# A change to a kernel

A Trainium2 kernel in raw Bass. Each change is traced through the code before it is run; then its result is given, and at the end why.

## The inputs

From the reference program:

~~~python
D_MODEL = 1024
BATCH = 1
SEQ = 512
DEPTH = 1
N_MIXERS = 2
EPS = 1e-6
POOL_WINDOWS = (2, 4, 8, 16)
POOL_GROUPS = 4
POOL_GC = D_MODEL // POOL_GROUPS
MLSTM_HEADS = 8
MLSTM_DV = D_MODEL // MLSTM_HEADS
MLSTM_DQK = MLSTM_DV // 2
QK_W = MLSTM_HEADS * MLSTM_DQK
V_W = MLSTM_HEADS * MLSTM_DV
IN_W = 2 * QK_W + 2 * V_W + 2 * MLSTM_HEADS
CONV_K = 4
CHUNK = 64
N_GROUPS = 4
EXPERTS_PER_GROUP = 4
N_EXPERTS = N_GROUPS * EXPERTS_PER_GROUP
TOP_K = 2
D_FF_EXPERT = D_MODEL // 2
N_POOL = (DEPTH + N_MIXERS - 1) // N_MIXERS
N_MLSTM = DEPTH // N_MIXERS
kernel_name = "hybrid_pool_mlstm_hmoe"
_drawn_inputs = setup_inputs
def setup_inputs(seed: int = 0) -> dict:
    key = jax.random.key(seed)
    ks = jax.random.split(key, 20)
    D = D_MODEL
    f32 = jnp.float32
    nrm = lambda k, shape, s: jax.random.normal(k, shape, f32) * s
    b_f = (jnp.tile(jnp.linspace(3.0, 6.0, MLSTM_HEADS, dtype=f32)[None], (N_MLSTM, 1))
           + nrm(ks[8], (N_MLSTM, MLSTM_HEADS), 0.1))
    return {
        "x": nrm(ks[0], (BATCH, SEQ, D), 1.0),
        "mix_norm": 1.0 + nrm(ks[1], (DEPTH, D), 0.02),
        "pool_w": nrm(ks[2], (N_POOL, POOL_GROUPS, POOL_GC, POOL_GC), POOL_GC ** -0.5),
        "pool_scale": 1.0 + nrm(ks[3], (N_POOL, D), 0.02),
        "w_in": nrm(ks[4], (N_MLSTM, D, IN_W), D ** -0.5),
        "conv_w": nrm(ks[5], (N_MLSTM, CONV_K, 2 * QK_W), CONV_K ** -0.5),
        "conv_b": nrm(ks[6], (N_MLSTM, 2 * QK_W), 0.01),
        "gate_bias_i": nrm(ks[7], (N_MLSTM, MLSTM_HEADS), 0.01),
        "gate_bias_f": b_f,
        "head_norm": 1.0 + nrm(ks[9], (N_MLSTM, V_W), 0.02),
        "w_out": nrm(ks[10], (N_MLSTM, V_W, D), V_W ** -0.5),
        "ffn_norm": 1.0 + nrm(ks[11], (DEPTH, D), 0.02),
        "w_group_router": nrm(ks[12], (DEPTH, D, N_GROUPS), D ** -0.5),
        "b_group_router": nrm(ks[13], (DEPTH, N_GROUPS), 0.01),
        "w_expert_router": nrm(ks[14], (DEPTH, D, N_EXPERTS), D ** -0.5),
        "b_expert_router": nrm(ks[15], (DEPTH, N_EXPERTS), 0.01),
        "w_gate": nrm(ks[16], (DEPTH, N_EXPERTS, D, D_FF_EXPERT), D ** -0.5),
        "w_up": nrm(ks[17], (DEPTH, N_EXPERTS, D, D_FF_EXPERT), D ** -0.5),
        "w_down": nrm(ks[18], (DEPTH, N_EXPERTS, D_FF_EXPERT, D), D_FF_EXPERT ** -0.5),
        "final_norm": 1.0 + nrm(ks[19], (D,), 0.02),
    }
def setup_inputs(seed=0):
    import zlib
    import numpy as np
    out = dict(_drawn_inputs(seed))
    spreads = {}
    factors = {'b_group_router': 7.232,
     'b_expert_router': 19.464,
     'final_norm': 8.014,
     'pool_scale': 3.102,
     'ffn_norm': 3.166}
    for name, (base, spread) in spreads.items():
        noise = np.random.default_rng([zlib.crc32(name.encode()), seed]).standard_normal(out[name].shape)
        drawn = base * np.exp(spread * noise) if base else spread * noise
        out[name] = __import__('jax').numpy.asarray(drawn.astype(out[name].dtype))
    for name, factor in factors.items():
        out[name] = (out[name] * factor).astype(out[name].dtype)
    return out
~~~

## The kernel

This version passes the check below. Parts that the changes do not touch are left out, as marked.

~~~python
from contextlib import ExitStack
import numpy as np
import concourse.bass as bass
from concourse import mybir
F32 = mybir.dt.float32
F32R = mybir.dt.float32r
F16 = mybir.dt.float16
I32 = mybir.dt.int32
ALU = mybir.AluOpType
ACT = mybir.ActivationFunctionType
AX = mybir.AxisListType
P = 128
EPS = 1e-6
WINDOWS = (2, 4, 8, 16)
TOP_K = 2
FAR = 1e30
FAR_ROW = 2048
BAND_NOW, BAND_PREV, BAND_FIRST, BANDS = 0, 4, 8, 12
IDENT, BEFORE, ONES, SLOT = 0, 1, 2, 3
VEC = 4 * P
DESC, TILE_NO, PAIR, TOKEN = VEC, VEC + 16, VEC + 24, VEC + 28
CONSTS = VEC + 32
def shape_constants(E, T):
# ... lines 24 to 31 left out
    c = np.zeros((P, CONSTS), np.float32)
    for n, block in ((IDENT, s == t), (BEFORE, s < t), (ONES, s >= 0), (SLOT, t)):
        c[:, n * P:(n + 1) * P] = block
    c[:, DESC:DESC + E] = E - np.arange(E)
    c[:, TILE_NO:TILE_NO + 8] = np.arange(8)
    for i in range(T // P):
        c[:, PAIR + i] = TOP_K * (i * P + np.arange(P)) - FAR_ROW
        c[:, TOKEN + i] = i * P + np.arange(P) - FAR_ROW
    return bands.reshape(P, BANDS * P), c
def build(nc, x, x_t, router, pool_w, pool_scale, ffn_norm, w_gate, w_up, w_down, final_norm, bands, consts,
          out, G):
    T, D = x.shape
    E, _, F = w_gate.shape
    EPG = E // G
    NT, ND, NF = T // P, D // P, F // P
    GC = D // len(WINDOWS)
    CPG = GC // P
    HALF = D // 2
    NR = G + E
    W = ND * F
    CHUNKS = 4
    C = W // CHUNKS
    BUFS = 4
    STEP = 3 * CHUNKS
    OV = TOP_K * T // P - 1
    assert E % 2 == 0 and NF * D == W and HALF == 512 and F == 512 and CPG == 2 and C == 2 * F == D
    LAST_BANK = 2
    DVE_HOTS = 6
    STEP0_HOTS = 12
    assert TOP_K * T <= FAR_ROW // 2 and BUFS == CHUNKS
    rows_dram = nc.dram_tensor("normed_rows", (T, D), F32, kind="Internal").ap()
    parts = nc.dram_tensor("expert_parts", (TOP_K * T, D), F32, kind="Internal").ap()
    with ExitStack() as ctx:
        def sb(name, shape, dt=F32):
            return ctx.enter_context(nc.sbuf_tensor(name, shape, dt))
        def sem(name):
            return ctx.enter_context(nc.semaphore(name))
        bank = [ctx.enter_context(nc.psum_tensor(f"bank{i}", [P, 512], F32)) for i in range(8)]
        raw = sb("raw", [P, 2, 3, W])
# ... lines 71 to 75 left out
        x_lo = sb("x_lo", [P, ND, P], F32R)
        sil = sb("sil", [P, F])
        act = sb("act", [P, F])
        act_hi = sb("act_hi", [P, NF, P], F32R)
        act_lo = sb("act_lo", [P, NF, P], F32R)
# ... lines 81 to 88 left out
        L = sb("L", [P, NT, NR])
# ... lines 90 to 93 left out
        oh = sb("oh", [P, TOP_K, NT, E])
        mask = sb("mask", [P, NT + 1, E], F16)
        pos = sb("pos", [P, 2, NT, E])
        value = sb("value", [P, NT, E, 2], F16)
        onehot = sb("onehot", [P, E, NT, P], F16)
        slots = sb("slots", [P, E, 2], I32)
        oslots = sb("oslots", [P, 2], I32)
        wk = sb("wk", [P, TOP_K, NT])
        w_last = sb("w_last", [P, TOP_K, NT])
        weighted = sb("weighted", [P, NT, P])
        weighted_T = sb("weighted_T", [P, NT, P])
# ... lines 105 to 127 left out
        wr = small[:, 2 * ND + NR:].rearrange("p (j n) -> p j n", j=ND)
        def block_of(n):
            return cst[:, n * P:(n + 1) * P]
        ident = block_of(IDENT)
# ... lines 132 to 140 left out
        w_loaded = [[[sem(f"w{m}_loaded{s}_{a}") for a in range(2)] for m in "gud"] for s in range(2)]
# ... lines 142 to 172 left out
        gx_loaded = [sem(f"gx_loaded{s}") for s in range(2)]
        yrow_free = sem("yrow_free")
        hi_ready = sem("hi_ready")
        lo_ready = sem("lo_ready")
        used = sem("used")
        xT_psum = sem("xT_psum")
        x_hi_ready = sem("x_hi_ready")
        x_lo_ready = sem("x_lo_ready")
        sil_ready = sem("sil_ready")
        act_ready = sem("act_ready")
        actT_psum = sem("actT_psum")
        act_hi_ready = sem("act_hi_ready")
        act_lo_ready = sem("act_lo_ready")
        y_ready = sem("y_ready")
# ... lines 187 to 196 left out
        weighted_ready = sem("weighted_ready")
        weighted_psum = sem("weighted_psum")
        weighted_T_ready = sem("weighted_T_ready")
# ... lines 200 to 206 left out
        block = ctx.enter_context(nc.Block())
        def chunks_before(e):
            return e * STEP - CHUNKS
        GATE, UP, DOWN = range(3)
        def weights(e, m):
            return (w_gate, w_up, w_down)[m][e].rearrange("(j p) n -> p j n", p=P)
        def raw_at(s, m):
            return raw[:, s, m, :].rearrange("p (j n) -> p j n", j=(ND, ND, NF)[m])
        def raw_chunk(s, m, c):
            return raw[:, s, m, c * C:(c + 1) * C]
        def halves(t):
            return [t[:, 4 * b:4 * b + 4, :] for b in range(2)]
        def bank4(n):
            return bank[n][:, :].rearrange("p (j t) -> p j t", j=4)
        @block.sync
        def _(sp):
            def load_pool_w(a):
                half = slice(a * (ND // 2), (a + 1) * (ND // 2))
                sp.dma_start(wp[:, half, :], pool_w[2 * a:2 * a + 2].rearrange("g (c p) d -> p (g c) d", p=P))\
                    .then_inc(pool_w_loaded[a], 16)
            def load_xT(i):
                sp.dma_start(xT[:, i], x_t[:, i]).then_inc(xT_loaded[i], 16)
# ... lines 229 to 236 left out
            def load(e, s, m, a):
                k = (ND, ND, NF)[m] // 2
                sp.dma_start(raw_at(s, m)[:, a * k:(a + 1) * k], weights(e, m)[:, a * k:(a + 1) * k])\
                    .then_inc(w_loaded[s][m][a], 16)
            def load_both(e, s, m):
                load(e, s, m, 0)
                load(e, s, m, 1)
# ... lines 244 to 246 left out
            sp.wait_ge(band_lo_ready, 1)
            load_both(0, 0, DOWN)
            sp.wait_ge(rows_stored, 16 * NT)
            load_both(1, 1, UP)
            sp.wait_ge(gx_loaded[0], 16)
            load_both(1, 1, GATE)
            load_both(1, 1, DOWN)
            def reload(e, s, m, chunks, third_before):
                for a in range(2):
                    sp.wait_ge(lo_ready, chunks + 2 * a + 2)
                    sp.wait_ge(*third_before[a])
                    load(e, s, m, a)
            reload(2, 0, GATE, 0, ((w_loaded[1][GATE][1], 16), (w_loaded[1][DOWN][0], 16)))
            reload(2, 0, UP, CHUNKS, ((w_loaded[1][DOWN][1], 16), (w_loaded[0][GATE][0], 32)))
            def reload_step(e, s, turn, turn_before, turn_two_before):
                n = e * STEP - (2 * STEP + CHUNKS)
                same, other = w_loaded[s], w_loaded[1 - s]
                reload(e, s, GATE, n, ((other[UP][1], turn_before), (same[DOWN][0], turn_two_before)))
                reload(e, s, UP, n + CHUNKS, ((same[DOWN][1], turn_two_before), (same[GATE][0], turn)))
                reload(e - 1, 1 - s, DOWN, n + 2 * CHUNKS, ((same[GATE][1], turn), (same[UP][0], turn)))
            with sp.Fori(1, E // 2 - 1) as it:
                turns = [sp.to_reg(it * 16 + 16 * n) for n in range(3)]
                reload_step(it * 2 + 1, 1, turns[1], turns[1], turns[0])
                reload_step(it * 2 + 2, 0, turns[2], turns[1], turns[1])
            reload_step(E - 1, 1, 8 * E, 8 * E, 8 * E - 16)
            reload(E - 1, 1, DOWN, chunks_before(E - 2) + 2 * CHUNKS,
                   ((w_loaded[1][UP][1], 8 * E), (w_loaded[0][DOWN][0], 8 * E)))
            sp.wait_ge(over_ready, 1)
            n_over = sp.value_load(over[0:1, 0:1], min_val=0, max_val=T)
            with sp.If(n_over > 0):
                sp.wait_ge(o_plan, 1)
                for j in range(OV):
                    e = sp.value_load(expert_no[0:1, j:j + 1], min_val=0, max_val=E - 1)
                    if j:
                        sp.wait_ge(o_pe, 5 * j)
                    for m in range(3):
                        sp.dma_start(raw_at(0, m), weights(e, m)).then_inc(o_w_loaded, 16)
                sp.wait_ge(o_stored, 16 * OV)
            sp.nop()
            sp.wait_ge(lo_ready, chunks_before(E - 1) + 3 * CHUNKS)
            sp.dma_start(fnorm, final_norm.partition_broadcast(P)).then_inc(fnorm_loaded, 16)
            sp.wait_ge(zeros_stored, 16)
            sp.wait_ge(y_stored, 16 * (E - 1))
            for i in range(NT):
                sp.dma_start(part[:, i], parts[i * TOP_K * P:(i + 1) * TOP_K * P, :]
                             .rearrange("(p k) d -> p k d", k=TOP_K)).then_inc(part_loaded[i], 16)
            for i in range(NT):
                sp.wait_ge(out_ready, i + 1)
                sp.dma_start(out[i * P:(i + 1) * P, :], h[:, i, :]).then_inc(out_stored, 16)
            sp.wait_ge(out_stored, 16 * NT)
        @block.gpsimd
        def _(pool):
# ... lines 299 to 309 left out
            def gather(index, parity, done):
                return pool.indirect_dma_start(gx[:, parity, :], None, rows_dram, bass.IndirectOffsetOnAxis(index, 0),
                                               bounds_check=T - 1, oob_is_err=False).then_inc(done, 16)
            def scatter(index, parity, done):
                pool.indirect_dma_start(parts, bass.IndirectOffsetOnAxis(index, 0), yrow[:, parity, :], None,
                                        bounds_check=TOP_K * T - 1, oob_is_err=False).then_inc(done, 16)
            def store_results(e):
                pool.wait_ge(y_ready, 2 * e + 2)
                scatter(slots[:, e, 0:1], e % 2, y_stored)
            pool.wait_ge(slots_ready, 1)
            gather(slots[:, 0, 1:2], 0, gx_loaded[0])
            def one_hots(experts):
                for e in experts:
                    for i in range(NT):
                        ins = pool.tensor_scalar(onehot[:, e, i, :], block_of(SLOT), pos[:, 1, i, e:e + 1],
                                                 None, ALU.is_equal)
                    ins.then_inc(pool_onehot_ready, 1)
            one_hots(range(DVE_HOTS, DVE_HOTS + 1))
            pool.wait_ge(slots_ready, 2)
            gather(slots[:, 1, 1:2], 1, gx_loaded[1])
            one_hots(range(DVE_HOTS + 1, DVE_HOTS + 3))
            pool.wait_ge(xT_psum, 2)
            gather(slots[:, 2, 1:2], 0, gx_loaded[0])
            one_hots(range(DVE_HOTS + 3, E))
            for e in range(E):
                if e < E - 3:
                    pool.wait_ge(xT_psum, 2 * (e + 2))
                    gather(slots[:, e + 3, 1:2], (e + 3) % 2, gx_loaded[(e + 3) % 2])
                if e == 1:
# ... lines 339 to 361 left out
        def _(actv):
            actv.dma_start(pscale, pool_scale.partition_broadcast(P)).then_inc(pscale_loaded, 16)
            for i in range(NT):
                actv.dma_start(h[:, i, :], x[i * P:(i + 1) * P, :]).then_inc(x_loaded[i], 16)
            def load_table(turn, function):
                actv.activation(table_out[:, turn:turn + 1], table_in[:, :], function)
            actv.wait_ge(table_in_cleared, 1)
            load_table(0, ACT.Sqrt)
            actv.wait_ge(gx_cleared, 1)
            def square(n, i):
                if n + i:
                    actv.wait_ge(squared, n * NT + i)
                actv.activation(gx[:, 0, :], h[:, i, :], ACT.Square, accum_out=ss[:, n, i:i + 1]).then_inc(squared, 1)
            def square_root(turn, n, cols):
                actv.wait_ge(inv_ready, turn)
                actv.activation(root[:, n, cols], inv[:, n, cols], ACT.Sqrt).then_inc(root_ready, 1)
            def norm_z(i):
                actv.wait_ge(z_psum, i + 1)
                for b in range(2):
                    cols = slice(b * HALF, (b + 1) * HALF)
                    actv.activation(z_hi[:, i, cols], bank[2 * i + b][:, :], ACT.Copy,
                                    scale=rstd[:, 0, i:i + 1]).then_inc(z_hi_ready, 1)
            def copy_hT(i):
                for b in range(2):
                    actv.wait_ge(hT_psum, 2 * i + b + 1)
                    actv.activation(hT[:, i, 4 * b:4 * b + 4, :], bank4(4 + b), ACT.Copy).then_inc(hT_ready, 1)
            def square_h(i):
                actv.wait_ge(h_ready, i + 1)
                square(1, i)
            def square_x(i):
                actv.wait_ge(x_loaded[i], 16)
                square(0, i)
# ... lines 394 to 403 left out
            actv.activation(band_now_prev[:, :, :], band_raw[:, BAND_NOW:BAND_FIRST], ACT.Copy)
            actv.activation(band_first, band_raw[:, BAND_FIRST:BANDS], ACT.Copy).then_inc(band_hi_ready, 1)
            actv.wait_ge(rstd_ready, 2)
            norm_z(2)
            norm_z(3)
            actv.wait_ge(consts_loaded, 16)
            actv.activation(count_by[:, :, :], cst[:, BEFORE * P:(ONES + 1) * P].rearrange("p (n t) -> p n t", n=2),
                            ACT.Copy).then_inc(count_by_ready, 1)
            square_h(0)
            copy_hT(0)
# ... lines 414 to 424 left out
            actv.activation(gcol[:, 7], gcol[:, 6], ACT.Exp).then_inc(exp_ready, 1)
            load_table(1, ACT.Silu)
            actv.wait_ge(logits_done, 1)
            def round_chunks(m, s, turn, first_chunk, wait=True, chunks=range(CHUNKS)):
                for c in chunks:
                    if c % 2 == 0:
                        actv.wait_ge(w_loaded[s][m][c // 2], turn)
                    if wait:
                        actv.wait_ge(used, first_chunk + (c + 1 - BUFS))
                    actv.activation(w_hi[:, c, :], raw_chunk(s, m, c), ACT.Copy).then_inc(hi_ready, 1)
            def rows_high(e):
                for b, dst in enumerate(halves(x_hi)):
                    actv.wait_ge(xT_psum, e * 2 + (b + 1))
                    actv.activation(dst, bank4(2 + b), ACT.Copy).then_inc(x_hi_ready, 1)
            def act_high(e):
                actv.wait_ge(actT_psum, e + 1)
                actv.activation(act_hi[:, :, :], bank4(4), ACT.Copy).then_inc(act_hi_ready, 1)
            def results(e, parity, first_bank=5):
                actv.wait_ge(yrow_free, e + 1)
                for b in range(2):
                    actv.activation(yrow[:, parity, b * HALF:(b + 1) * HALF], bank[first_bank + b][:, :], ACT.Copy)\
                        .then_inc(y_ready, 1)
            def step(e, s, turn, turn_before, first=False, second=False, last=False):
                n = 0 if first else chunks_before(e)
                round_chunks(GATE, s, turn, n, wait=not first)
                if not first:
                    if not second:
                        results(e - 2, s)
                    act_high(e - 1)
                round_chunks(UP, s, turn, n + CHUNKS)
                if not first:
                    actv.wait_ge(act_ready, e)
                actv.activation(sil[:, :], bank[0][:, :], ACT.Silu).then_inc(sil_ready, 1)
                if not first:
                    round_chunks(DOWN, 1 - s, turn_before, n + 2 * CHUNKS)
                if not last:
                    rows_high(e + 1)
            rows_high(0)
            step(0, 0, 16, None, first=True)
            step(1, 1, 16, 16, second=True)
            with actv.Fori(1, E // 2 - 1) as it:
                step(it * 2, 0, it * 16 + 16, it * 16)
                step(it * 2 + 1, 1, it * 16 + 16, it * 16 + 16)
            step(E - 2, 0, 8 * E, 8 * E - 16)
            actv.wait_ge(weighted_psum, 1)
            actv.activation(weighted_T[:, :, :], bank4(7), ACT.Copy).then_inc(weighted_T_ready, 1)
            step(E - 1, 1, 8 * E, 8 * E, last=True)
            round_chunks(DOWN, 1, 8 * E, chunks_before(E), chunks=range(CHUNKS // 2))
            act_high(E - 1)
            results(E - 2, 0)
            round_chunks(DOWN, 1, 8 * E, chunks_before(E), chunks=range(CHUNKS // 2, CHUNKS))
            actv.wait_ge(used, chunks_before(E) + CHUNKS)
            results(E - 1, 1, LAST_BANK)
            actv.wait_ge(over_ready, 1)
            n_over = actv.value_load(over[0:1, 0:1], min_val=0, max_val=T)
            with actv.If(n_over > 0):
                actv.wait_ge(yrow_free, E + 1)
                with actv.Fori(0, OV) as j:
                    actv.wait_ge(o_pe, j * 5 + 3)
                    actv.activation(sil[:, :], bank[0][:, :], ACT.Silu).then_inc(o_act, 1)
                    actv.wait_ge(o_pe, j * 5 + 4)
                    actv.activation(oactT, bank4(4), ACT.Copy).then_inc(o_act, 1)
                    actv.wait_ge(o_pe, j * 5 + 5)
                    for b in range(2):
                        actv.activation(yrow[:, 0, b * HALF:(b + 1) * HALF], bank[5 + b][:, :], ACT.Copy)\
                            .then_inc(o_act, 1)
            actv.nop()
# ... lines 492 to 497 left out
        def _(v):
            steps = {"dve": 0, "o_dve_plan": 0}
            def chain(ins, own="dve"):
                done = dve if own == "dve" else o_dve_plan
                steps[own] += 1
                ins.then_inc(done, 1)
                v.wait_ge(done, steps[own])
            def rsqrt_mean(turn, n, cols):
                v.wait_ge(squared, n * NT + cols.stop)
                chain(v.tensor_scalar(ms[:, n, cols], ss[:, n, cols], 1.0 / D, EPS, ALU.mult, ALU.add))
                v.reciprocal(inv[:, n, cols], ms[:, n, cols]).then_inc(inv_ready, 1)
                v.wait_ge(root_ready, turn)
                chain(v.tensor_tensor(newton[:, n, cols], root[:, n, cols], root[:, n, cols], ALU.mult))
                chain(v.tensor_tensor(newton[:, n, cols], newton[:, n, cols], ms[:, n, cols], ALU.mult))
                chain(v.tensor_scalar(newton[:, n, cols], newton[:, n, cols], -0.5, 1.5, ALU.mult, ALU.add))
                return v.tensor_tensor(rstd[:, n, cols], newton[:, n, cols], root[:, n, cols], ALU.mult)
            def rest(dst, src, high):
                return v.tensor_tensor(dst, src, high.bitcast(F32), ALU.subtract)
            v.wait_ge(small_loaded, 16)
            v.wait_ge(pscale_loaded, 16)
            for j in range(ND):
# ... lines 519 to 521 left out
                v.scalar_tensor_tensor(wp[:, j, :], wp[:, j, :], mixn[:, j:j + 1], pscale[:, g * GC:(g + 1) * GC],
                                       ALU.mult, ALU.mult).then_inc(wp_ready, 1)
            def z_low(i):
                for b in range(2):
                    v.wait_ge(z_hi_ready, 2 * i + b + 1)
                    cols = slice(b * HALF, (b + 1) * HALF)
                    v.scalar_tensor_tensor(z_lo[:, i, cols], bank[2 * i + b][:, :], rstd[:, 0, i:i + 1],
                                           z_hi[:, i, cols].bitcast(F32), ALU.mult, ALU.subtract)\
                        .then_inc(z_lo_ready, 1)
            def add_mixed(i):
                v.wait_ge(mix_done, i + 1)
                for b in range(2):
                    cols = slice(b * HALF, (b + 1) * HALF)
                    ins = v.tensor_tensor(h[:, i, cols], bank[2 * (i % 2) + b][:, :], h[:, i, cols], ALU.add)
                ins.then_inc(h_ready, 1)
            def norm_rows(i):
                v.scalar_tensor_tensor(rows[:, i, :], h[:, i, :], rstd[:, 1, i:i + 1], ffnb, ALU.mult, ALU.mult)\
                    .then_inc(r_ready, 1)
# ... lines 540 to 548 left out
            z_low(3)
            v.tensor_tensor(wr, wr, ffnn.unsqueeze(2).to_broadcast([P, ND, NR]), ALU.mult).then_inc(wr_ready, 1)
            v.memset(mask[:, NT, :], 0.0)
            add_mixed(0)
# ... lines 553 to 567 left out
            def wide(col, n):
                return col.unsqueeze(2).to_broadcast([P, NT, n])
            def first_largest(vals, n, top, tmp, one_hot, rank):
                chain(v.tensor_tensor(tmp, vals, wide(top, n), ALU.is_equal))
                chain(v.tensor_tensor(tmp, tmp, cst[:, DESC + E - n:DESC + E].unsqueeze(1)
                                      .to_broadcast([P, NT, n]), ALU.mult))
                chain(v.tensor_reduce(rank, tmp, AX.X, ALU.max))
                chain(v.tensor_tensor(one_hot, tmp, wide(rank, n), ALU.is_equal))
# ... lines 576 to 588 left out
            first_largest(em[:, 1], E, gcol[:, 4], etmp[:, 1], oh[:, 1], gcol[:, 5])
            v.tensor_tensor(mask[:, 0:NT, :], oh[:, 0], oh[:, 1], ALU.add).then_inc(mask_ready, 1)
            v.tensor_tensor(gcol[:, 6], gcol[:, 4], gcol[:, 2], ALU.subtract).then_inc(diff_ready, 1)
            v.tensor_tensor(value[:, :, :, 0], oh[:, 1], wide(cst[:, PAIR:PAIR + NT], E), ALU.add)
            chain(v.tensor_copy(value[:, :, :, 1], wide(cst[:, TOKEN:TOKEN + NT], E)))
            v.wait_ge(pos_done, 1)
            chain(v.scalar_tensor_tensor(pos[:, 0], bank[1][:, 0:NT * E].rearrange("p (i e) -> p i e", i=NT), 1.0,
                                         mask[:, 0:NT, :], ALU.add, ALU.mult))
            chain(v.tensor_scalar(pos[:, 1], pos[:, 0], -1.0, None, ALU.add))
            def one_hots(experts):
                for e in experts:
                    for i in range(NT):
                        ins = v.tensor_scalar(onehot[:, e, i, :], block_of(SLOT), pos[:, 1, i, e:e + 1], None,
                                              ALU.is_equal)
                    ins.then_inc(onehot_ready, 1)
            one_hots(range(2))
            def slot_numbers(dst, src):
                return v.tensor_scalar(dst, src, float(FAR_ROW), None, ALU.add)
            slot_bank = bank[7][:, 0:2 * E].rearrange("p (e w) -> p e w", w=2)
            v.wait_ge(slot_psum, 1)
            slot_numbers(slots[:, 0, :], bank[6][:, 0:2]).then_inc(slots_ready, 1)
            v.tensor_copy(cnt[:, 0], bank[1][:, NT * E:NT * E + E])
            one_hots(range(2, DVE_HOTS))
            v.wait_ge(exp_ready, 2)
            chain(v.tensor_reduce(gcol[:, 8], gtmp[:, 1], AX.X, ALU.add))
            chain(v.scalar_tensor_tensor(gcol[:, 9], gcol[:, 7], 1.0, gcol[:, 8], ALU.add, ALU.mult))
            chain(v.reciprocal(wk[:, 0], gcol[:, 9]))
            chain(v.tensor_tensor(wk[:, 1], wk[:, 0], gcol[:, 7], ALU.mult))
            chain(v.tensor_reduce(cmax[:, 0:1], cnt[:, 0], AX.X, ALU.max))
            chain(v.tensor_scalar(cmax[:, 1:2], cmax[:, 0:1], -float(P), 0.0, ALU.add, ALU.max))
            v.tensor_copy(over[:, :], cmax[:, 1:2]).then_inc(over_ready, 1)
            v.wait_ge(slot_psum, DVE_HOTS)
            slot_numbers(slots[:, 1:DVE_HOTS, :], slot_bank[:, 1:DVE_HOTS, :]).then_inc(slots_ready, 1)
            def rests_of_chunks(m, s, first_chunk, chunks=range(CHUNKS)):
                for c in chunks:
                    v.wait_ge(hi_ready, first_chunk + (c + 1))
                    rest(w_lo[:, c, :], raw_chunk(s, m, c), w_hi[:, c, :]).then_inc(lo_ready, 1)
            def rows_low(e):
                for b, (dst, high) in enumerate(zip(halves(x_lo), halves(x_hi))):
                    v.wait_ge(x_hi_ready, e * 2 + (b + 1))
                    rest(dst, bank4(2 + b), high).then_inc(x_lo_ready, 1)
            def act_low(e):
                v.wait_ge(act_hi_ready, e + 1)
                rest(act_lo[:, :, :], bank4(4), act_hi[:, :, :]).then_inc(act_lo_ready, 1)
            def step(e, s, first=False, second=False, last=False):
                n = 0 if first else chunks_before(e)
                rests_of_chunks(GATE, s, n)
                if not first:
                    act_low(e - 1)
                rests_of_chunks(UP, s, n + CHUNKS)
                if not first:
                    rests_of_chunks(DOWN, 1 - s, n + 2 * CHUNKS, range(CHUNKS - 1))
                v.wait_ge(sil_ready, e + 1)
                v.wait_ge(used, n + 2 * CHUNKS)
                v.tensor_tensor(act[:, :], sil[:, :], bank[1][:, :], ALU.mult).then_inc(act_ready, 1)
                if not first:
                    rests_of_chunks(DOWN, 1 - s, n + 2 * CHUNKS, range(CHUNKS - 1, CHUNKS))
                if not last:
                    rows_low(e + 1)
                if second:
                    v.wait_ge(slot_psum, E)
                    slot_numbers(slots[:, DVE_HOTS:E, :], slot_bank[:, DVE_HOTS:E, :]).then_inc(slots_ready, 1)
            rows_low(0)
            step(0, 0, first=True)
            step(1, 1, second=True)
            with v.Fori(1, E // 2 - 1) as it:
                step(it * 2, 0)
                step(it * 2 + 1, 1)
            step(E - 2, 0)
            for k in range(TOP_K):
                ins = v.tensor_tensor(w_last[:, k], oh[:, k, :, E - 1], wk[:, k], ALU.mult)
            chain(ins)
            chain(v.tensor_tensor(w_last[:, 0], w_last[:, 0], w_last[:, 1], ALU.add))
            for i in range(NT):
                ins = v.tensor_scalar(weighted[:, i, :], onehot[:, E - 1, i, :], w_last[:, 0, i:i + 1], None, ALU.mult)
            ins.then_inc(weighted_ready, 1)
            step(E - 1, 1, last=True)
            rests_of_chunks(DOWN, 1, chunks_before(E), range(CHUNKS // 2))
            act_low(E - 1)
            rests_of_chunks(DOWN, 1, chunks_before(E), range(CHUNKS // 2, CHUNKS))
            n_over = v.value_load(over[0:1, 0:1], min_val=0, max_val=T)
            with v.If(n_over > 0):
                def plan(ins):
                    chain(ins, "o_dve_plan")
                plan(v.memset(cnt[:, 1], 0.0))
                for n in range(1, NT):
                    plan(v.scalar_tensor_tensor(cnt[:, 1], cnt[:, 0], float(n * P), cnt[:, 1], ALU.is_gt, ALU.add))
                src = 1
                for n in range(4):
                    dst = 2 + n % 2
                    d = 1 << n
                    v.tensor_copy(cnt[:, dst, 0:d], cnt[:, src, 0:d])
                    plan(v.tensor_tensor(cnt[:, dst, d:E], cnt[:, src, d:E], cnt[:, src, 0:E - d], ALU.add))
                    src = dst
                over_all = [P, OV, E]
                passed, mine = ovc[:, 0], ovc[:, 2]
                plan(v.tensor_tensor(passed, cnt[:, src].unsqueeze(1).to_broadcast(over_all),
                                      cst[:, TILE_NO:TILE_NO + OV].unsqueeze(2).to_broadcast(over_all), ALU.is_le))
                plan(v.tensor_reduce(ovf[:, 0, 0:OV], passed, AX.X, ALU.add))
                plan(v.tensor_tensor(ovc[:, 1], passed, cnt[:, 1].unsqueeze(1).to_broadcast(over_all), ALU.mult))
                plan(v.tensor_reduce(ovf[:, 1, 0:OV], ovc[:, 1], AX.X, ALU.add))
                plan(v.tensor_tensor(ovf[:, 2, 0:OV], cst[:, TILE_NO:TILE_NO + OV], ovf[:, 1, 0:OV], ALU.subtract))
                plan(v.tensor_scalar(ovf[:, 3, 0:OV], ovf[:, 2, 0:OV], 1.0, float(P), ALU.add, ALU.mult))
                v.tensor_scalar(mine[:, :, 0:1], passed[:, :, 0:1], -1.0, 1.0, ALU.mult, ALU.add)
                plan(v.tensor_tensor(mine[:, :, 1:E], passed[:, :, 0:E - 1], passed[:, :, 1:E], ALU.subtract))
                for i in range(NT):
# ... lines 695 to 704 left out
                for j in range(OV):
                    if j:
                        v.wait_ge(o_stored, 16 * j)
                    for i in range(NT):
                        ins = v.tensor_scalar(onehot[:, 0, i, :], block_of(SLOT), opos[:, 1, i, j:j + 1], None,
                                              ALU.is_equal)
                    ins.then_inc(o_dve, 1)
                    v.wait_ge(o_pe, 5 * j + 1)
                    slot_numbers(oslots[:, :], bank[7][:, 0:2]).then_inc(o_slots_ready, 1)
                    v.wait_ge(o_pe, 5 * j + 2)
                    v.tensor_copy(halves(oxT)[0], bank4(2))
                    v.tensor_copy(halves(oxT)[1], bank4(3)).then_inc(o_dve, 1)
                    v.wait_ge(o_act, 4 * j + 1)
                    v.tensor_tensor(act[:, :], sil[:, :], bank[1][:, :], ALU.mult).then_inc(o_dve, 1)
            v.nop()
            v.wait_ge(fnorm_loaded, 16)
            def add_parts(i):
                v.wait_ge(part_loaded[i], 16)
                for k in range(TOP_K):
                    chain(v.scalar_tensor_tensor(h[:, i, :], part[:, i, k, :], wk[:, k, i:i + 1], h[:, i, :],
                                                 ALU.mult, ALU.add))
                v.wait_ge(last_psum, i + 1)
                for b in range(2):
                    cols = slice(b * HALF, (b + 1) * HALF)
                    ins = v.tensor_tensor(h[:, i, cols], bank[2 * i + b][:, :], h[:, i, cols], ALU.add)
                ins.then_inc(sum_ready, 1)
            def finish(i):
                chain(rsqrt_mean(5 + i, 2, slice(i, i + 1)))
                v.scalar_tensor_tensor(h[:, i, :], h[:, i, :], rstd[:, 2, i:i + 1], fnorm,
                                       ALU.mult, ALU.mult).then_inc(out_ready, 1)
            add_parts(0)
            for i in range(1, NT):
# ... lines 737 to 740 left out
        def _(pe):
            def project(i):
                pe.wait_ge(xT_loaded[i], 16)
                for j in range(ND):
                    if i == 0:
                        pe.wait_ge(wp_ready, j + 1)
                    g, c = j // CPG, j % CPG
                    last = pe.matmul(bank[2 * i + g // 2][:, (g % 2) * GC:(g % 2 + 1) * GC],
                                     xT[:, i, j, :], wp[:, j, :], start=(c == 0), stop=(c == CPG - 1))
                last.then_inc(z_psum, 1)
# ... lines 751 to 769 left out
            def transpose_h(i):
                pe.wait_ge(h_ready, i + 1)
                if i:
                    pe.wait_ge(hT_ready, 2 * i)
                for b in range(2):
                    for j in range(4):
                        last = pe.transpose(bank[4 + b][:, j * P:(j + 1) * P],
                                            h[:, i, (4 * b + j) * P:(4 * b + j + 1) * P], ident)
                    last.then_inc(hT_psum, 1)
            def logits(i):
                pe.wait_ge(hT_ready, 2 * i + 2)
                if i == 0:
                    pe.wait_ge(z_lo_ready, 2 * NT)
                for j in range(ND):
                    last = pe.matmul(bank[6][:, i * NR:(i + 1) * NR], hT[:, i, j, :], wr[:, j, :],
                                     start=(j == 0), stop=(j == ND - 1))
                return last
# ... lines 787 to 809 left out
            def slot_sums(dst, hot, values):
                for i in range(NT):
                    last = pe.matmul(dst, hot[:, i, :], values(i), start=(i == 0), stop=(i == NT - 1))
                return last
            def slot_sums_of(e):
                slot_sums(bank[7 if e else 6][:, 2 * e:2 * e + 2], onehot[:, e], lambda i: value[:, i, e, :]).then_inc(slot_psum, 1)
            for e in range(DVE_HOTS):
                pe.wait_ge(onehot_ready, e + 1)
                slot_sums_of(e)
            def rows_transposed(parity, done):
                for b in range(2):
                    for j in range(4):
                        n = 4 * b + j
                        last = pe.transpose(bank[2 + b][:, j * P:(j + 1) * P], gx[:, parity, n * P:(n + 1) * P], ident)
                    if done:
                        last.then_inc(done, 1)
                return last
            def act_transposed():
                for j in range(NF):
                    last = pe.transpose(bank[4][:, j * P:(j + 1) * P], act[:, j * P:(j + 1) * P], ident)
                return last
            def multiply_chunk(n, c, tiles, high, low):
                pe.wait_ge(hi_ready, n + (c + 1))
                for dst, k, cols, start, _ in tiles:
                    pe.matmul(dst, high[:, k, :], w_hi[:, c, cols], start=start, stop=False)
                    pe.matmul(dst, low[:, k, :], w_hi[:, c, cols], start=False, stop=False)
                pe.wait_ge(lo_ready, n + (c + 1))
                for dst, k, cols, _, stop in tiles:
                    last = pe.matmul(dst, high[:, k, :], w_lo[:, c, cols], start=False, stop=stop)
                last.then_inc(used, 1)
            def up_or_gate(m, n):
                for c in range(CHUNKS):
                    multiply_chunk(n, c, [(bank[m][:, :], 2 * c + a, slice(a * F, (a + 1) * F),
                                           c + a == 0, (c, a) == (CHUNKS - 1, 1)) for a in range(2)], x_hi, x_lo)
            def down(n, first_bank=5):
                for c in range(CHUNKS):
                    multiply_chunk(n, c, [(bank[first_bank + b][:, :], c, slice(b * HALF, (b + 1) * HALF),
                                           c == 0, c == CHUNKS - 1) for b in range(2)], act_hi, act_lo)
            def step(e, s, loads, first=False, last=False, more_slots=()):
                n = 0 if first else chunks_before(e)
                pe.wait_ge(x_hi_ready, e * 2 + 2)
                pe.wait_ge(x_lo_ready, e * 2 + 2)
                up_or_gate(GATE, n)
                up_or_gate(UP, n + CHUNKS)
                if not last:
                    pe.wait_ge(gx_loaded[1 - s], loads)
                    rows_transposed(1 - s, xT_psum)
                for k in more_slots:
                    pe.wait_ge(pool_onehot_ready, k - DVE_HOTS + 1)
                    slot_sums_of(k)
                if not first:
                    pe.wait_ge(act_hi_ready, e)
                    pe.wait_ge(act_lo_ready, e)
                    down(n + 2 * CHUNKS)
                pe.wait_ge(act_ready, e + 1)
                act_transposed().then_inc(actT_psum, 1)
            pe.wait_ge(gx_loaded[0], 16)
            rows_transposed(0, xT_psum)
            step(0, 0, 16, first=True, more_slots=range(DVE_HOTS, STEP0_HOTS))
            step(1, 1, 32, more_slots=range(STEP0_HOTS, E))
            with pe.Fori(1, E // 2 - 1) as it:
                step(it * 2, 0, it * 16 + 16)
                step(it * 2 + 1, 1, it * 16 + 32)
            step(E - 2, 0, 8 * E)
            pe.wait_ge(weighted_ready, 1)
            for i in range(NT):
                last = pe.transpose(bank[7][:, i * P:(i + 1) * P], weighted[:, i, :], ident)
            last.then_inc(weighted_psum, 1)
            step(E - 1, 1, None, last=True)
            pe.wait_ge(act_hi_ready, E)
            pe.wait_ge(act_lo_ready, E)
            down(chunks_before(E), LAST_BANK)
            pe.wait_ge(y_ready, 2 * E)
            pe.wait_ge(over_ready, 1)
            n_over = pe.value_load(over[0:1, 0:1], min_val=0, max_val=T)
            with pe.If(n_over > 0):
                pe.wait_ge(o_plan, 1)
                for j in range(OV):
                    pe.wait_ge(o_dve, 3 * j + 1)
                    slot_sums(bank[7][:, 0:2], onehot[:, 0], lambda i: ovalue[:, i, j, :]).then_inc(o_pe, 1)
                    pe.wait_ge(o_gx_loaded, 16 * j + 16)
                    rows_transposed(0, None).then_inc(o_pe, 1)
                    pe.wait_ge(o_dve, 3 * j + 2)
                    pe.wait_ge(o_w_loaded, 48 * j + 48)
                    for m in (GATE, UP):
                        for k in range(ND):
                            last = pe.matmul(bank[m][:, :], oxT[:, k, :], raw_at(0, m)[:, k, :],
                                             start=(k == 0), stop=(k == ND - 1))
                    last.then_inc(o_pe, 1)
                    pe.wait_ge(o_dve, 3 * j + 3)
                    act_transposed().then_inc(o_pe, 1)
                    pe.wait_ge(o_act, 4 * j + 2)
                    for b in range(2):
                        for k in range(NF):
                            last = pe.matmul(bank[5 + b][:, :], oactT[:, k, :],
                                             raw_at(0, DOWN)[:, k, b * HALF:(b + 1) * HALF],
                                             start=(k == 0), stop=(k == NF - 1))
                    last.then_inc(o_pe, 1)
            pe.nop()
            pe.wait_ge(weighted_T_ready, 1)
            for i in range(NT):
                for b in range(2):
# ... lines 912 to 914 left out
def kernel(**inputs):
    import concourse.bacc as bacc
    from concourse.bass_utils import run_bass_kernel_spmd
    def of(name):
        a = np.ascontiguousarray(inputs[name])
        return a if name == "final_norm" else a.reshape(a.shape[1:])
    x = of("x")
    T, D = x.shape
    w_group, w_expert = of("w_group_router"), of("w_expert_router")
    G, E = w_group.shape[1], w_expert.shape[1]
# ... lines 925 to 939 left out
    for name, a in arrays.items():
        maps[f"in_{name}"] = a
        aps.append(nc.dram_tensor(f"in_{name}", a.shape, mybir.dt.from_np(a.dtype), kind="ExternalInput").ap())
    aps.append(nc.dram_tensor("out", x.shape, F32, kind="ExternalOutput").ap())
# ... lines 944 to 947 left out
~~~

## The check

Each version is built for the chip and then run in the instruction-level simulator with its race detector on. The run must end, and the outputs must be finite and agree with the reference within bounds. A version can fail by a data race, a semaphore race, a deadlock, NaN or inf, wrong values, a read of memory that it has not written, or a refusal by the build. The simulator fills memory that was never written with NaN and refuses most reads of bytes that still belong to an earlier tile.

## Change 1, to the kernel above

~~~diff
--- before.py
+++ after.py
@@ -268,9 +268,14 @@
                 turns = [sp.to_reg(it * 16 + 16 * n) for n in range(3)]
                 reload_step(it * 2 + 1, 1, turns[1], turns[1], turns[0])
                 reload_step(it * 2 + 2, 0, turns[2], turns[1], turns[1])
-            reload_step(E - 1, 1, 8 * E, 8 * E, 8 * E - 16)
+            reload(E - 2, 0, DOWN, chunks_before(E - 3) + 2 * CHUNKS,
+                   ((w_loaded[0][UP][1], 8 * E), (w_loaded[1][DOWN][0], 8 * E - 16)))
+            reload(E - 1, 1, GATE, chunks_before(E - 3),
+                   ((w_loaded[1][DOWN][1], 8 * E - 16), (w_loaded[0][DOWN][0], 8 * E)))
+            reload(E - 1, 1, UP, chunks_before(E - 3) + CHUNKS,
+                   ((w_loaded[0][DOWN][1], 8 * E), (w_loaded[1][GATE][0], 8 * E)))
             reload(E - 1, 1, DOWN, chunks_before(E - 2) + 2 * CHUNKS,
-                   ((w_loaded[1][UP][1], 8 * E), (w_loaded[0][DOWN][0], 8 * E)))
+                   ((w_loaded[1][GATE][1], 8 * E), (w_loaded[1][UP][0], 8 * E)))
             sp.wait_ge(over_ready, 1)
             n_over = sp.value_load(over[0:1, 0:1], min_val=0, max_val=T)
             with sp.If(n_over > 0):
@@ -283,7 +288,7 @@
                         sp.dma_start(raw_at(0, m), weights(e, m)).then_inc(o_w_loaded, 16)
                 sp.wait_ge(o_stored, 16 * OV)
             sp.nop()
-            sp.wait_ge(lo_ready, chunks_before(E - 1) + 3 * CHUNKS)
+            sp.wait_ge(lo_ready, chunks_before(E - 1) + CHUNKS)
             sp.dma_start(fnorm, final_norm.partition_broadcast(P)).then_inc(fnorm_loaded, 16)
             sp.wait_ge(zeros_stored, 16)
             sp.wait_ge(y_stored, 16 * (E - 1))
@@ -444,7 +449,7 @@
                 for b in range(2):
                     actv.activation(yrow[:, parity, b * HALF:(b + 1) * HALF], bank[first_bank + b][:, :], ACT.Copy)\
                         .then_inc(y_ready, 1)
-            def step(e, s, turn, turn_before, first=False, second=False, last=False):
+            def step(e, s, turn, turn_before, first=False, second=False):
                 n = 0 if first else chunks_before(e)
                 round_chunks(GATE, s, turn, n, wait=not first)
                 if not first:
@@ -457,8 +462,9 @@
                 actv.activation(sil[:, :], bank[0][:, :], ACT.Silu).then_inc(sil_ready, 1)
                 if not first:
                     round_chunks(DOWN, 1 - s, turn_before, n + 2 * CHUNKS)
-                if not last:
-                    rows_high(e + 1)
+                rows_high(e + 1)
+            actv.wait_ge(weighted_psum, 1)
+            actv.activation(weighted_T[:, :, :], bank4(4), ACT.Copy).then_inc(weighted_T_ready, 1)
             rows_high(0)
             step(0, 0, 16, None, first=True)
             step(1, 1, 16, 16, second=True)
@@ -466,13 +472,18 @@
                 step(it * 2, 0, it * 16 + 16, it * 16)
                 step(it * 2 + 1, 1, it * 16 + 16, it * 16 + 16)
             step(E - 2, 0, 8 * E, 8 * E - 16)
-            actv.wait_ge(weighted_psum, 1)
-            actv.activation(weighted_T[:, :, :], bank4(7), ACT.Copy).then_inc(weighted_T_ready, 1)
-            step(E - 1, 1, 8 * E, 8 * E, last=True)
-            round_chunks(DOWN, 1, 8 * E, chunks_before(E), chunks=range(CHUNKS // 2))
+            n = chunks_before(E - 1)
+            round_chunks(DOWN, 0, 8 * E, n, chunks=range(CHUNKS // 2))
+            results(E - 3, 1)
+            act_high(E - 2)
+            round_chunks(DOWN, 0, 8 * E, n, chunks=range(CHUNKS // 2, CHUNKS))
+            round_chunks(GATE, 1, 8 * E, n + CHUNKS)
+            results(E - 2, 0)
+            round_chunks(UP, 1, 8 * E, n + 2 * CHUNKS)
+            actv.wait_ge(act_ready, E - 1)
+            actv.activation(sil[:, :], bank[0][:, :], ACT.Silu).then_inc(sil_ready, 1)
+            round_chunks(DOWN, 1, 8 * E, chunks_before(E))
             act_high(E - 1)
-            results(E - 2, 0)
-            round_chunks(DOWN, 1, 8 * E, chunks_before(E), chunks=range(CHUNKS // 2, CHUNKS))
             actv.wait_ge(used, chunks_before(E) + CHUNKS)
             results(E - 1, 1, LAST_BANK)
             actv.wait_ge(over_ready, 1)
@@ -614,6 +625,14 @@
             chain(v.scalar_tensor_tensor(gcol[:, 9], gcol[:, 7], 1.0, gcol[:, 8], ALU.add, ALU.mult))
             chain(v.reciprocal(wk[:, 0], gcol[:, 9]))
             chain(v.tensor_tensor(wk[:, 1], wk[:, 0], gcol[:, 7], ALU.mult))
+            for k in range(TOP_K):
+                ins = v.tensor_tensor(w_last[:, k], oh[:, k, :, E - 1], wk[:, k], ALU.mult)
+            chain(ins)
+            chain(v.tensor_tensor(w_last[:, 0], w_last[:, 0], w_last[:, 1], ALU.add))
+            for i in range(NT):
+                ins = v.tensor_scalar(weighted[:, i, :], block_of(SLOT), pos[:, 1, i, E - 1:E],
+                                      w_last[:, 0, i:i + 1], ALU.is_equal, ALU.mult)
+            ins.then_inc(weighted_ready, 1)
             chain(v.tensor_reduce(cmax[:, 0:1], cnt[:, 0], AX.X, ALU.max))
             chain(v.tensor_scalar(cmax[:, 1:2], cmax[:, 0:1], -float(P), 0.0, ALU.add, ALU.max))
             v.tensor_copy(over[:, :], cmax[:, 1:2]).then_inc(over_ready, 1)
@@ -630,7 +649,7 @@
             def act_low(e):
                 v.wait_ge(act_hi_ready, e + 1)
                 rest(act_lo[:, :, :], bank4(4), act_hi[:, :, :]).then_inc(act_lo_ready, 1)
-            def step(e, s, first=False, second=False, last=False):
+            def step(e, s, first=False, second=False):
                 n = 0 if first else chunks_before(e)
                 rests_of_chunks(GATE, s, n)
                 if not first:
@@ -643,8 +662,7 @@
                 v.tensor_tensor(act[:, :], sil[:, :], bank[1][:, :], ALU.mult).then_inc(act_ready, 1)
                 if not first:
                     rests_of_chunks(DOWN, 1 - s, n + 2 * CHUNKS, range(CHUNKS - 1, CHUNKS))
-                if not last:
-                    rows_low(e + 1)
+                rows_low(e + 1)
                 if second:
                     v.wait_ge(slot_psum, E)
                     slot_numbers(slots[:, DVE_HOTS:E, :], slot_bank[:, DVE_HOTS:E, :]).then_inc(slots_ready, 1)
@@ -655,17 +673,17 @@
                 step(it * 2, 0)
                 step(it * 2 + 1, 1)
             step(E - 2, 0)
-            for k in range(TOP_K):
-                ins = v.tensor_tensor(w_last[:, k], oh[:, k, :, E - 1], wk[:, k], ALU.mult)
-            chain(ins)
-            chain(v.tensor_tensor(w_last[:, 0], w_last[:, 0], w_last[:, 1], ALU.add))
-            for i in range(NT):
-                ins = v.tensor_scalar(weighted[:, i, :], onehot[:, E - 1, i, :], w_last[:, 0, i:i + 1], None, ALU.mult)
-            ins.then_inc(weighted_ready, 1)
-            step(E - 1, 1, last=True)
-            rests_of_chunks(DOWN, 1, chunks_before(E), range(CHUNKS // 2))
+            n = chunks_before(E - 1)
+            rests_of_chunks(DOWN, 0, n, range(CHUNKS // 2))
+            act_low(E - 2)
+            rests_of_chunks(DOWN, 0, n, range(CHUNKS // 2, CHUNKS))
+            rests_of_chunks(GATE, 1, n + CHUNKS)
+            rests_of_chunks(UP, 1, n + 2 * CHUNKS)
+            v.wait_ge(sil_ready, E)
+            v.wait_ge(used, n + 3 * CHUNKS)
+            v.tensor_tensor(act[:, :], sil[:, :], bank[1][:, :], ALU.mult).then_inc(act_ready, 1)
+            rests_of_chunks(DOWN, 1, chunks_before(E))
             act_low(E - 1)
-            rests_of_chunks(DOWN, 1, chunks_before(E), range(CHUNKS // 2, CHUNKS))
             n_over = v.value_load(over[0:1, 0:1], min_val=0, max_val=T)
             with v.If(n_over > 0):
                 def plan(ins):
@@ -845,15 +863,14 @@
                 for c in range(CHUNKS):
                     multiply_chunk(n, c, [(bank[first_bank + b][:, :], c, slice(b * HALF, (b + 1) * HALF),
                                            c == 0, c == CHUNKS - 1) for b in range(2)], act_hi, act_lo)
-            def step(e, s, loads, first=False, last=False, more_slots=()):
+            def step(e, s, loads, first=False, more_slots=()):
                 n = 0 if first else chunks_before(e)
                 pe.wait_ge(x_hi_ready, e * 2 + 2)
                 pe.wait_ge(x_lo_ready, e * 2 + 2)
                 up_or_gate(GATE, n)
                 up_or_gate(UP, n + CHUNKS)
-                if not last:
-                    pe.wait_ge(gx_loaded[1 - s], loads)
-                    rows_transposed(1 - s, xT_psum)
+                pe.wait_ge(gx_loaded[1 - s], loads)
+                rows_transposed(1 - s, xT_psum)
                 for k in more_slots:
                     pe.wait_ge(pool_onehot_ready, k - DVE_HOTS + 1)
                     slot_sums_of(k)
@@ -863,6 +880,10 @@
                     down(n + 2 * CHUNKS)
                 pe.wait_ge(act_ready, e + 1)
                 act_transposed().then_inc(actT_psum, 1)
+            pe.wait_ge(weighted_ready, 1)
+            for i in range(NT):
+                last = pe.transpose(bank[4][:, i * P:(i + 1) * P], weighted[:, i, :], ident)
+            last.then_inc(weighted_psum, 1)
             pe.wait_ge(gx_loaded[0], 16)
             rows_transposed(0, xT_psum)
             step(0, 0, 16, first=True, more_slots=range(DVE_HOTS, STEP0_HOTS))
@@ -871,11 +892,16 @@
                 step(it * 2, 0, it * 16 + 16)
                 step(it * 2 + 1, 1, it * 16 + 32)
             step(E - 2, 0, 8 * E)
-            pe.wait_ge(weighted_ready, 1)
-            for i in range(NT):
-                last = pe.transpose(bank[7][:, i * P:(i + 1) * P], weighted[:, i, :], ident)
-            last.then_inc(weighted_psum, 1)
-            step(E - 1, 1, None, last=True)
+            n = chunks_before(E - 1)
+            pe.wait_ge(act_hi_ready, E - 1)
+            pe.wait_ge(act_lo_ready, E - 1)
+            down(n)
+            pe.wait_ge(x_hi_ready, 2 * E)
+            pe.wait_ge(x_lo_ready, 2 * E)
+            up_or_gate(GATE, n + CHUNKS)
+            up_or_gate(UP, n + 2 * CHUNKS)
+            pe.wait_ge(act_ready, E)
+            act_transposed().then_inc(actT_psum, 1)
             pe.wait_ge(act_hi_ready, E)
             pe.wait_ge(act_lo_ready, E)
             down(chunks_before(E), LAST_BANK)
~~~

### Trace

1. The hunks in order, with E=16, NT=4, CHUNKS=BUFS=4 and `chunks_before(e)=12e-4`:
   - Sync tail: the loads become DOWN14, GATE15, UP15, DOWN15, with new `lo_ready` and `w_loaded` thresholds.
   - `fnorm` load: the `lo_ready` threshold goes from 188 to 180.
   - ACT `step`: `last` goes. The `weighted_T` copy moves ahead of `rows_high(0)` and reads bank 4 instead of 7.
   - ACT tail: DOWN14 chunks 0-1, `results(13,1)`, `act_high(14)`, DOWN14 chunks 2-3, GATE15, `results(14,0)`, UP15, Silu, DOWN15, `act_high(15)`, `results(15,1,2)`.
   - DVE: `w_last` and `weighted` are computed early, `weighted` from `pos` instead of `onehot`. `last` goes and the tail is reordered.
   - PE: `last` goes, the `weighted` transposes move early into bank 4, and the tail becomes `down(n)`, gate, up, `act_transposed`, final down.

2. Sync thresholds. Slot 0 DOWN last held expert 12, consumed in step 13 at chunks 160-163; `chunks_before(13)+8 = 160`. Slot 1 GATE and UP last held expert 13, at 152-155 and 156-159; the code gives 152 and 156. Slot 1 DOWN held 13, read in step 14 at 172-175; the code gives 172. All match.

3. Third-before semaphores. The last loop trip (it=6) ends with UP14_0, UP14_1, D13_0, D13_1. D14_0 waits UP14_1 at 128 (eighth slot 0 load), and D14_1 waits D13_0 at 112 (seventh slot 1 load). G15_0 waits D13_1 at 112, G15_1 waits D14_0 at 128. U15 waits D14_1 and G15_0, D15 waits G15_1 and U15_0, all at 128. Each wait names a load already issued, so nothing blocks for ever.

4. Does `fnorm` at `lo_ready` 180 land on live bytes? In the new order, 180 means DOWN14 (176-179) is consumed, which is the last read of raw slot 0. Slot 1 may still be live. Where `fnorm` and `part` lie is in left-out lines, so this place stays undecided.

5. Early `weighted` on DVE. `oh[:, k, :, E-1]` is complete before `value` and `mask`. `wk[:,0]` and `wk[:,1]` are each chained before the `w_last` multiplies, and `w_last[:,0]` is chained before it is a scalar. `pos[:,1]` was chained before the one-hots. The instruction takes two `[P,1]` fp32 scalars, of one dtype as the Trainium skill's page on DVE scalar operands requires. Its value is (slot==pos) times weight, equal to the old product. Legal and initialised.

6. Could the early handshake deadlock? DVE reaches `weighted_ready` after `exp_ready` 2, which ACT issues before its new wait on `weighted_psum`. PE issues the six slot sums before waiting `weighted_ready`, so DVE's `slot_psum` 1 is met. The chain DVE, PE, ACT has no back edge.

7. Bank 4 early. The earlier contents are the hT transposes; `logits(3)` makes PE wait `hT_ready` 8, so ACT has copied them. The next write is `act_transposed` in step 0, and PE's `x_hi_ready` 2 wait precedes it; ACT raises that after the `weighted_T` copy. Ordered on the printed lines; left-out PE lines between are not visible.

8. Chunk numbers of the tail, with n=176. ACT, DVE and PE all take DOWN14 at 176-179, GATE15 at 180-183, UP15 at 184-187 and DOWN15 at 188-191. DVE's `used` wait of 188 covers UP15, and ACT's last UP chunk waits `used` 184, covering bank 0 before Silu. `act_ready` 15 guards `sil`. Consistent.

9. Is `results(13,1)` ordered after the matmuls it evacuates? It reads banks 5 and 6, which PE's `down(13)` writes in step 14: `down(n + 2 * CHUNKS)` with n=164, so chunks 172-175. Each chunk increments `used`, so `down(13)` is finished only at `used` 176.

10. How steady state orders this: in step e, `results(e - 2, s)` follows all four GATE chunks. The wait is `used >= first_chunk + (c + 1 - BUFS)`; for c=3 that equals n, meaning every chunk of the previous step, down included. For e=14 it is `used` 164 before `results(12)`, and `down(12)` was 160-163. Closed there by the fourth chunk.

11. The new tail issues only chunks c=0 and c=1 before `results(13,1)`. Their waits are 176+1-4=173 and 176+2-4=174. `used` 174 says chunks 172 and 173 are done; 174 and 175, the last two accumulating chunks into banks 5 and 6, may be pending or running.

12. Does another ACT wait close the gap?
    - `rows_high(15)` at the end of step 14 waits `xT_psum` 32, but PE transposes those rows before `down(13)`.
    - The Silu of step 14 waits `act_ready` 14, which DVE raised in step 13.
    - `w_loaded[0][DOWN][0]` at 128 depends on `lo_ready` 162 and older loads.
    - `yrow_free` 14, inside `results`, concerns the yrow buffer's reuse. Its increments are in left-out Pool lines, but the printed Pool waits (`xT_psum` at most 28, `y_ready` of earlier experts) carry nothing later than `down(13)`.
    - `actT_psum` 15, raised after `down(13)` in PE order, would close it, but it is waited in `act_high(14)`, one line after `results(13,1)`.
    The old tail put `act_high(E - 1)` before `results(E - 2, 0)` after its two-chunk half, and that order is what the new half lacks.

13. What the overlap means. ACT reads banks 5 and 6 on all partitions while PE may write the same banks. The Trainium skill's PSUM page says such access by two engines in one bank and quadrant is a collision the hardware neither stalls nor arbitrates. ACT is let through at `used` 174, with PE two chunks short, so the overlap is likely and the pair is unordered whatever the timing.

14. Remaining places. `results(14,0)` follows GATE15 c=3, `used` 180, and `down(14)` ends at 180: ordered. PE's `down(14)` waits `act_hi_ready` 15, behind `results(13)` in ACT order, so the overwrite is held. `results(15)` waits `used` 192. `act_low(14)` reads bank 4 before `act_lo_ready` 15, which PE awaits before transposing expert 15.

15. Weighing. No cycle and no illegal operand was found, and the values of `weighted` are unchanged. The one established fault is step 12's unordered read of banks 5 and 6 against chunks 174-175. Wrong rows for expert 13 would follow, but the race detector should meet the unordered pair first. The `fnorm` placement is a lesser unknown. The forecast is a data race.

Verdict before the run: it fails with a data race (chance of passing: 4 in 100).

### Result

The version failed with a data race.

~~~text
PsumBankConflict: PSUM bank conflict (core 0): Activation READ(bank5) and the earlier PE WRITE(bank5) both use PSUM bank 5, partitions 0-31, and nothing orders them: the earlier instruction is PE instruction #1468 and engine Activation is only synchronized with PE instructions through #1457.
Prior Instruction I-2785 :  PE Matmult wait:S[lo_ready]>=176 out=[dt.float32@bank5_set:[[512, 128], [1, 512]]] in=[dt.float32r@w_lo_set+3072:[[4096, 128], [1, 512]], dt.float32r@act_hi_set+384:[[512, 128], [1, 128]]] start_tensor_calc=False stop_tensor_calc=True tile_size=(128, 128) tile_position=(0, 0) 
Current Instruction I-1016 : ACT Activation wait:S[yrow_free]>=14 out=[dt.float32@yrow_set+1024:[[2048, 128], [1, 512]]] in=[dt.float32@bank5_set:[[512, 128], [1, 512]], 0, 1, 0] func=ActivationFunctionType.Copy  update:S[y_ready]++1
~~~

## Trying a fix

Step 12 found it: "PE instruction #1468" is chunk 175's last bank-5 write, while #1457 ends chunk 173, the `used` 174 of step 11. Swapping in `act_high(E - 2)` first would unguard `down(14)`'s overwrite; a wait for `used` 176 before `results(E - 3, 1)` orders both sides.

~~~diff
--- before.py
+++ after.py
@@ -475,4 +475,5 @@
             n = chunks_before(E - 1)
             round_chunks(DOWN, 0, 8 * E, n, chunks=range(CHUNKS // 2))
+            actv.wait_ge(used, n)
             results(E - 3, 1)
             act_high(E - 2)
~~~

With `n` at 176, ACT reads banks 5 and 6 only after chunk 175, and PE's next write there still waits for `act_hi_ready` 15 behind that read. Chunks 172-175 need only hi and lo chunks that ACT and DVE issue in step 14, so no cycle arises. What remains is the early bank 4 handshake and the `fnorm` placement, both resting partly on left-out lines; a pass is likely. Chance of passing: 87 in 100.

The patched version passed the check.

The run bears out that the wait for `used` 176 orders the copy after `down(13)`. The wait alone does not order "both sides": `down(14)` is held because `act_high(E - 2)`, which raises `act_hi_ready` to 15, still follows the copy. The patched version was not run on a chip. The forecast's "need only hi and lo chunks" is too narrow: PE's step 14 also waits for `gx_loaded` and for `act_hi_ready` and `act_lo_ready` 14. The patch cures the fault and gives up only the unsafe overlap. No other printed place shows the slip. The bank 4 handshake and the `fnorm` load passed, but no run tested either alone.

## Why change 1 failed

The deciding rule is that two engines on one PSUM bank and quadrant need ordering, whichever comes first. The Trainium skill's PSUM page adds that the chip raises an error and that colliding reads mostly return wrong data, so a chip is exposed too (not run). Before the change, `results(13)` came after all four GATE chunks of step 15, and the last of them waited for the whole of `down(13)`.

The trace in hindsight. Steps 9 to 12 decided it. The message settles step 12's doubt about `yrow_free`: that wait brought no later PE instruction with it.

Step 12 ends with the order that "the new half lacks". That order alone would not have been enough here: the old tail sent its last `down` to `LAST_BANK`, while `down(14)` writes banks 5 and 6 again, and step 14's guard holds only while `results(13)` stays ahead of `act_high(14)`. The patched version keeps that order and adds the count.

Step 4 is false in "the last read of raw slot 0": with `n_over > 0`, PE also reads `raw_at(0, m)`, although sync then waits for `o_stored` before it loads `fnorm`. Where `fnorm` and `part` lie remains in left-out lines. Step 1 is false in "new `lo_ready`" thresholds for the sync tail: `reload_step(E - 1, ...)` also has n = 152, so DOWN14, GATE15, UP15 and DOWN15 keep the bases 160, 152, 156 and 172, and only their order and `w_loaded` waits change. Step 7 rested partly on unseen PE lines, and step 12 on unseen Pool lines.

To carry over. When a PSUM evacuation moves, as here where a steady-state step is unrolled, recompute the completion count that the earlier waits on that engine reach and compare it with the last matmul of the group that it reads. If an instruction is moved up with its wait to fix it, check what that instruction's increment releases on PE.
